# A change to a kernel

A Trainium2 kernel in raw Bass. Each change is traced through the code before it is run; then its result is given, and at the end why.

## The inputs

From the reference program:

~~~python
D_MODEL = 2048
BATCH = 1
SEQ = 512
DEPTH = 1
MIX_WIDTH = D_MODEL
MLSTM_WIDTH = MIX_WIDTH // 2
ATTN_WIDTH = MIX_WIDTH - MLSTM_WIDTH
MLSTM_HEADS = 4
MLSTM_HEAD_DIM = MLSTM_WIDTH // MLSTM_HEADS
MLSTM_CHUNK = 128
CONV_WIDTH = 5
ATTN_HEAD_DIM = 128
ATTN_HEADS = ATTN_WIDTH // ATTN_HEAD_DIM
ATTN_KV_HEADS = 2
ATTN_KV_WIDTH = ATTN_KV_HEADS * ATTN_HEAD_DIM
WINDOW = 128
ATTN_BLOCK = 128
ROPE_THETA = 10000.0
D_FF = -(-(8 * D_MODEL) // (3 * 256)) * 256
N_GATES = 4 * MLSTM_HEADS
IN_PROJ = 4 * MLSTM_WIDTH + N_GATES + ATTN_WIDTH + 2 * ATTN_KV_WIDTH
EPS = 1e-6
NEG_INF = -1e30
kernel_name = 'hymba_mlstm_swa_adaln_block'
_drawn_inputs = setup_inputs
def setup_inputs(seed: int = 0) -> dict:
    key = jax.random.key(seed)
    ks = jax.random.split(key, 20)
    f32 = jnp.float32
    s_d = D_MODEL ** -0.5
    x = jax.random.normal(ks[0], (BATCH, SEQ, D_MODEL), f32)
    c = jax.random.normal(ks[1], (BATCH, D_MODEL), f32)
    positions = (jnp.arange(SEQ, dtype=jnp.int32)[None, :]
                 + jax.random.randint(ks[2], (BATCH, 1), 0, 4096, dtype=jnp.int32))
    w_ada = jax.random.normal(ks[3], (DEPTH, D_MODEL, 6 * D_MODEL), f32) * s_d
    b_ada = 0.02 * jax.random.normal(ks[4], (DEPTH, 6 * D_MODEL), f32)
    g_norm1 = 1.0 + 0.02 * jax.random.normal(ks[5], (DEPTH, D_MODEL), f32)
    g_norm2 = 1.0 + 0.02 * jax.random.normal(ks[6], (DEPTH, D_MODEL), f32)
    w_in = jax.random.normal(ks[7], (DEPTH, D_MODEL, IN_PROJ), f32) * s_d
    f_bias = jnp.linspace(3.0, 6.0, MLSTM_HEADS, dtype=f32)
    zero_b = jnp.zeros((MLSTM_HEADS,), f32)
    base = jnp.concatenate([zero_b, f_bias, zero_b, f_bias])
    b_gates = base[None, :] + 0.1 * jax.random.normal(ks[8], (DEPTH, N_GATES), f32)
    w_conv = jax.random.normal(ks[9], (DEPTH, CONV_WIDTH, 2 * MLSTM_WIDTH), f32) * (CONV_WIDTH ** -0.5)
    b_conv = 0.02 * jax.random.normal(ks[10], (DEPTH, 2 * MLSTM_WIDTH), f32)
    g_mlstm_out = 1.0 + 0.02 * jax.random.normal(ks[11], (DEPTH, MLSTM_WIDTH), f32)
    sink = 0.5 * jax.random.normal(ks[12], (DEPTH, ATTN_HEADS), f32)
    g_attn_out = 1.0 + 0.02 * jax.random.normal(ks[13], (DEPTH, ATTN_WIDTH), f32)
    w_out = jax.random.normal(ks[14], (DEPTH, MIX_WIDTH, D_MODEL), f32) * (MIX_WIDTH ** -0.5)
    w_gate = jax.random.normal(ks[15], (DEPTH, D_MODEL, D_FF), f32) * s_d
    w_up = jax.random.normal(ks[16], (DEPTH, D_MODEL, D_FF), f32) * s_d
    w_down = jax.random.normal(ks[17], (DEPTH, D_FF, D_MODEL), f32) * (D_FF ** -0.5)
    g_final = 1.0 + 0.02 * jax.random.normal(ks[18], (D_MODEL,), f32)
    return {'x': x, 'c': c, 'positions': positions, 'w_ada': w_ada, 'b_ada': b_ada,
            'g_norm1': g_norm1, 'g_norm2': g_norm2, 'w_in': w_in, 'b_gates': b_gates,
            'w_conv': w_conv, 'b_conv': b_conv, 'g_mlstm_out': g_mlstm_out, 'sink': sink,
            'g_attn_out': g_attn_out, 'w_out': w_out, 'w_gate': w_gate, 'w_up': w_up,
            'w_down': w_down, 'g_final': g_final}
def setup_inputs(seed=0):
    import zlib
    import numpy as np
    out = dict(_drawn_inputs(seed))
    spreads = {}
    factors = {'g_norm1': 8.0,
     'g_norm2': 4.296,
     'b_conv': 8.0,
     'g_mlstm_out': 8.0,
     'sink': 8.0,
     'g_attn_out': 6.919,
     'g_final': 2.819}
    for name, (base, spread) in spreads.items():
        noise = np.random.default_rng([zlib.crc32(name.encode()), seed]).standard_normal(out[name].shape)
        drawn = base * np.exp(spread * noise) if base else spread * noise
        out[name] = __import__('jax').numpy.asarray(drawn.astype(out[name].dtype))
    for name, factor in factors.items():
        out[name] = (out[name] * factor).astype(out[name].dtype)
    return out
~~~

## The kernel

This version passes the check below. Parts that the changes do not touch are left out, as marked.

~~~python
from contextlib import ExitStack
import numpy as np
import concourse.bass as bass
from concourse import mybir
F32 = mybir.dt.float32
F32R = mybir.dt.float32r
I32 = mybir.dt.int32
ALU = mybir.AluOpType
ACT = mybir.ActivationFunctionType
AX = mybir.AxisListType
P = 128
D = 2048
S = 512
KT = D // P
TB = S // P
# ... lines 16 to 19 left out
AD = 128
# ... lines 21 to 24 left out
SLOT = 2048
EPS = 1e-6
# ... lines 27 to 37 left out
C_G1, C_G2, C_GF, C_BC, C_GM, C_GA, C_C, C_BA, C_WC, C_END = 0, 16, 32, 48, 64, 72, 80, 96, 192, 272
PAIRS = [(i, j) for i in range(TB) for j in range(i + 1)]
PAIR = {p: n for n, p in enumerate(PAIRS)}
GR = 36
# ... lines 42 to 54 left out
def program(nc, x, c, positions, w_ada, b_ada, g1, g2, w_in, b_gates, w_conv, b_conv, gm, sink, ga,
            w_out, w_gate, w_up, w_down, gf, rope_inv, out):
    ctx = ExitStack()
    with ctx:
# ... lines 59 to 61 left out
        def size(shape):
            n = 4
            for k in shape[1:]:
                n *= k
            return (n + 31) // 32 * 32
# ... lines 67 to 70 left out
        def region(base, names):
            got, off = [], base
            for name, shape, dt in names:
                got.append(at(name, shape, dt, off))
                off += size(shape)
            return got, off
        ident = sb("ident", [P, P])
        mask3 = sb("mask3", [P, 3 * P])
        ones = sb("ones", [P, P])
        cols = sb("cols", [P, C_END])
        modp = sb("modp", [P, 12, KT])
        mod = sb("mod", [P, 6, KT])
# ... lines 83 to 94 left out
        ssq, rsx, halfneg, dd, rr, mv, ve, rs, st6 = (
# ... lines 96 to 98 left out
        wraw = [sb(f"wraw{i}", [P, SLOT]) for i in range(2)]
        whi = [sb(f"whi{i}", [P, SLOT], F32R) for i in range(2)]
        wlo = [sb(f"wlo{i}", [P, SLOT], F32R) for i in range(2)]
# ... lines 102 to 106 left out
        (h_hi, h_lo), _ = region(big, [("h_hi", [P, KT, S], F32R), ("h_lo", [P, KT, S], F32R)])
        (o_hi, o_lo), _ = region(big, [("o_hi", [P, KT, S], F32R), ("o_lo", [P, KT, S], F32R)])
        (f_hi, f_lo), _ = region(big, [("f_hi", [P, KT, S], F32R), ("f_lo", [P, KT, S], F32R)])
        (yout, gfb), _ = region(big, [("yout", [P, TB, D], F32), ("gfb", [P, D], F32)])
        mix = top[0]
        (mT, qk, convin, sigo, vT, V, Pt, Et, bc, md), end1 = region(mix, [
            ("mT", [P, 8, S], F32), ("qk", [P, 4, S], F32), ("convin", [P, 4, S + 4], F32),
            ("sigo", [P, 2, S], F32), ("vT", [P, 2, S], F32), ("V", [P, TB, HD + 1], F32),
            ("Pt", [P, 2, 5, P], F32), ("Et", [P, 5, P], F32), ("bc", [P, 2, S], F32), ("md", [P, 2, P], F32)])
        vT_off = mix + size([P, 8, S]) + size([P, 4, S]) + size([P, 4, S + 4]) + size([P, 2, S])
        (hm,), _ = region(vT_off, [("hm", [P, TB, HD], F32)])
# ... lines 118 to 120 left out
        (stg, posi, ang, kf, ar2, junk), _ = region(big, [
            ("stg", [P, 3, P], F32), ("posi", [P, S], I32), ("ang", [P, S], F32), ("kf", [P, S], F32),
            ("ar2", [P, S], F32), ("junk", [P, D], F32)])
# ... lines 124 to 127 left out
        (aout,), _ = region(mix, [("aout", [P, TB, AH * AD], F32)])
        (sc, pr, prT, sm, ajunk), _ = region(big + 8 * S * 4, [
            ("sc", [P, 2, 3 * P], F32), ("pr", [P, 2, 3 * P], F32), ("prT", [P, 2, 3 * P], F32),
            ("sm", [P, 32, 4], F32), ("ajunk", [P, AH * AD], F32)])
        (xT, xs0, xs1, sqt, ssum), end3 = region(mix, [
# ... lines 133 to 138 stand in the diff
        gs = at("gs", [P, 4, S], F32, araw_off + 8 * S * 4)
        assert max(end0, end1, end2, end3) <= 229344, (top[0], end0, end1, end2, end3)
        ps = [ctx.enter_context(nc.psum_tensor(f"ps{i}", [P, S], F32)) for i in range(8)]
# ... lines 142 to 149 left out
        ada_acc, ada_sum, modp_ok, mod_ok = map(sem, ["ada_acc", "ada_sum", "modp_ok", "mod_ok"])
        hhi_ok, hlo_ok = map(sem, ["hhi_ok", "hlo_ok"])
        w_ld = [sem("w_ld0"), sem("w_ld1")]
        whi_ok, wlo_ok, w_used = map(sem, ["whi_ok", "wlo_ok", "w_used"])
# ... lines 154 to 162 left out
        as_ps, nm_ok, ex_ok, es_ok, pt_ps, pt_sb, pv_ps, ao_ok = map(
            sem, ["as_ps", "nm_ok", "ex_ok", "es_ok", "pt_ps", "pt_sb", "pv_ps", "ao_ok"])
        assq_ok, ams_ok, ars_ok, aon_ok, at_ps, ohi_ok, olo_ok, mhi_ok, mlo_ok = map(
# ... lines 166 to 168 left out
        vhi_ok, vlo_ok, v_used = map(sem, ["vhi_ok", "vlo_ok", "v_used"])
        c_sb, ct_ps, c_add, sq_ok, ssum_ok, ssum0 = map(
            sem, ["c_sb", "ct_ps", "c_add", "sq_ok", "ssum_ok", "ssum0"])
        n_ps, n_ms, n_rs, n_dg, n_bc, n_mul, fhi_ok, flo_ok = map(
            sem, ["n_ps", "n_ms", "n_rs", "n_dg", "n_bc", "n_mul", "fhi_ok", "flo_ok"])
        f_free, sig_ok, ahi_ok, alo_ok = map(sem, ["f_free", "sig_ok", "ahi_ok", "alo_ok"])
        yt_ps, y_sb, gf_ld, y_ok, y_okb, y_out = map(sem, ["yt_ps", "y_sb", "gf_ld", "y_ok", "y_okb", "y_out"])
        dve_chain, pool_chain = map(sem, ["dve_chain", "pool_chain"])
        NB = 45
        NC_, ND = 16, 132
        HALF0 = [(0, 0), (0, 1), (1, 0), (1, 1)]
        ROPE = [convin[:, i, 2:2 + S] for i in range(4)] + [sigo[:, i, :] for i in range(2)] + \
# ... lines 181 to 186 stand in the diff
            return h * 16 + (4 * g + 5 + i)
        def w3(t, k):
            return t[:].rearrange("p (k c) -> p k c", k=k)
        block = ctx.enter_context(nc.Block())
        @block.sync
        def _(sp):
# ... lines 193 to 243 left out
            body(4, lambda g: slice(tail[g], tail[g] + 256), slice(2 * D, 3 * D), 8)
            for j in range(5):
                if j < 4:
                    w_slot((1 + j) % 2, 41 + j, slice(COL_AQ + 512 + (j // 2) * 256, COL_AQ + 768 + (j // 2) * 256), j % 2)
                for i in range(2 if j else 0):
                    ada_slot(i, 40 + 2 * (j - 1) + i, slice(3 * D, 4 * D), 8 + 2 * (j - 1) + i)
            def v_load(par, v, w, krow, col, wait=True):
                if wait:
                    sp.wait_ge(vlo_ok, v - 1)
                sp.dma_start(w3(wraw[par], 4), w[0, krow, col].rearrange("(k p) c -> p k c", p=P))\
                    .then_inc(v_ld[par], 16)
            for v in range(NC_):
                u, ks = v // 4, v % 4
                if v < 2:
# ... lines 258 to 264 stand in the diff
                        sp.wait_ge(ct_ps, u - 1)
                    sp.dma_start(xs[u % 2][:], x[0, :, u * 512:u * 512 + 512].rearrange("(b p) c -> p b c", p=P))\
# ... lines 267 to 290 left out
        def _(pool):
# ... lines 292 to 310 left out
            def body(h, mixing, steps=8, last=NB):
                for j in range(steps):
                    if not isinstance(h, int) or 3 + 8 * h + j < last:
                        lo(3 + 8 * h + j, (1 + j) % 2)
                    if mixing and j == 4:
                        pool.wait_ge(var_ok, h)
                        pool.tensor_tensor(rs, ve, halfneg, ALU.pow).then_inc(rs_ok, 1)
            for s in range(3):
                lo(s, s % 2)
            body(0, False)
            with pool.Fori(1, HEADS) as h:
# ... lines 322 to 344 stand in the diff
            act.wait_ge(cst_ok, 1)
            A(tiny[:, 40:56], cols[:, C_C:C_C + 16], ACT.Sigmoid).then_inc(silu_sig, 1)
            for tb in range(TB):
# ... lines 348 to 350 left out
                A(junk[:], xst[tb % 2][:], ACT.Square, accum_out=ssq[:, tb:tb + 1]).then_inc(ssq_ok, 1)
# ... lines 352 to 367 left out
            for kt in range(KT):
                A(h_hi[:, kt, :], xnT[:, kt, :], ACT.Identity, scale=mod[:, 1, kt:kt + 1],
                  bias=mod[:, 0, kt:kt + 1]).then_inc(hhi_ok, 1)
# ... lines 371 to 391 left out
            def exps(m, i, base):
# ... lines 393 to 395 left out
                for j in range(i + 1):
                    col = PAIR[(i, j)] * GR
                    A(Et[:, j, :], md[:, 0, :] if j == i else bc[:, 0, i * P:(i + 1) * P], ACT.Exp, scale=-1.0,
                      bias=acol[:, bass.ds(m + col, 1)])
                for j in range(i, TB):
                    col = PAIR[(3 - i, 3 - j)] * GR + 32
                    last = A(Et[:, j + 1, :], md[:, 1, :] if j == i else bc[:, 1, i * P:(i + 1) * P], ACT.Exp,
                             scale=-1.0, bias=acol[:, bass.ds(m + col, 1)])
                last.then_inc(e_ok, 1)
            def rot(k):
                if k >= 2:
                    act.wait_ge(rope_ok, k - 1)
                act.wait_ge(proj_sb, (33, 34, 35, 36, 39, 40, 41, 42, 43, 44)[k])
                R = Pt[:, k % 2, 0:4, :].rearrange("p a b -> p (a b)")
                A(R[0:64, :], ROPE[k][64:P, :], ACT.Copy)
                A(R[64:P, :], ROPE[k][0:64, :], ACT.Copy).then_inc(rot_ok, 1)
            def body(h, kind, steps=8):
                mixing = kind in ("head", "tail")
                m = h - 1
                for j in range(steps):
# ... lines 416 to 455 left out
                    if j == 7:
                        act.wait_ge(vtr_ps, h + 1)
                        for i in range(2):
                            A(V[:, 2 * i:2 * i + 2, 0:HD], ps[4 + i][:].rearrange("p (c e) -> p c e", c=2),
                              ACT.Copy).then_inc(v_ok, 1)
# ... lines 461 to 465 left out
                body(h, "head")
            body(4, "tail")
# ... lines 468 to 490 stand in the diff
                if u >= 2:
                    act.wait_ge(pt_ps, u - 1)
                A(pr[:, u % 2, 0:w], sc[:, u % 2, 0:w], ACT.Exp, scale=-1.0, bias=sm[:, u, 0:1],
                  accum_out=sm[:, u, 1:2]).then_inc(ex_ok, 1)
# ... lines 495 to 531 stand in the diff
                    if isinstance(c4, int) and c4 == 0:
                        pass
                    else:
                        act.wait_ge(alo_ok, c4 + (i - 3))
                    A(gs[:, i, :], ps[i][:], ACT.Sigmoid).then_inc(sig_ok, 1)
            def u_unit(uu):
# ... lines 538 to 544 stand in the diff
                    u_unit(1)
                split_step(16, k)
            with act.Fori(0, NCH - 1) as i:
                for k in range(12):
# ... lines 549 to 552 left out
                    split_step(i * 12 + 24, k)
            for k in range(4):
# ... lines 555 to 561 stand in the diff
                A(yout[:, tb, :], yout[:, tb, :], ACT.Copy, scale=rs[:, tb:tb + 1]).then_inc(y_okb, 1)
        @block.vector
        def _(dve):
# ... lines 565 to 567 left out
            V_.tensor_copy(cols[:, 0:C_WC + 80], ps[7][:, 0:C_END]).then_inc(cst_ok, 1)
# ... lines 569 to 580 left out
            def ada_take(n, which, bank):
                dve.wait_ge(ada_sum, n + 1)
                j = 4 * (n % 4) if isinstance(n, int) else None
                V_.tensor_reduce(modp[:, which, j:j + 4], ps[bank][:].rearrange("p (a b) -> p a b", a=4), AX.X, ALU.add)\
                    .then_inc(modp_ok, 1)
# ... lines 586 to 625 left out
            def add_bias(q):
                ch.link(V_.tensor_tensor(mod[:, q, :], modp[:, q, :], modp[:, q + 6, :], ALU.add))
                ch.link(V_.tensor_tensor(mod[:, q, :], mod[:, q, :], cols[:, C_BA + 16 * q:C_BA + 16 * q + 16], ALU.add))
# ... lines 629 to 749 left out
            def mlstm_out(m):
                dve.wait_ge(ht_ps, m + 1)
                dve.wait_ge(proj_sb, m * 8 + 8)
                for d in range(2):
                    last = V_.scalar_tensor_tensor(
# ... lines 755 to 774 left out
            def rope(k):
                dve.wait_ge(rot_ok, k + 1)
                if k == 0:
                    dve.wait_ge(trig_ok, 3)
                R = Pt[:, k % 2, 0:4, :].rearrange("p a b -> p (a b)")
                ch.link(V_.tensor_tensor(ROPE[k], ROPE[k], cosT[:], ALU.mult))
                ch.link(V_.tensor_tensor(R, R, sinT[:], ALU.mult))
                V_.tensor_tensor(ROPE[k], ROPE[k], R, ALU.add).then_inc(rope_ok, 1)
            def ada_b(par, m_base, j, kt, first, cnt):
                dve.wait_ge(ada_ld[2 + par], cnt)
                if first:
                    V_.tensor_scalar(acc[:], araw[par][:], csil[:, kt:kt + 1], None, ALU.mult).then_inc(ada_acc, 1)
                else:
                    dve.wait_ge(ada_acc, m_base + (32 + j))
                    V_.scalar_tensor_tensor(out=acc[:], in0=araw[par][:], scalar=csil[:, kt:kt + 1], in1=acc[:],
                                            op0=ALU.mult, op1=ALU.add).then_inc(ada_acc, 1)
            def body(h, kind, steps=8):
                mixing = kind in ("head", "tail")
                m = h - 1
                for j in range(steps):
# ... lines 795 to 830 left out
                    if kind != "end" and j in (6, 7):
                        which = h + 2 if kind != "tail" else 2 + 6
                        for b in range(2):
                            dve.wait_ge(ada_sum, h * 4 + (17 + 2 * (j - 6) + b))
                            q = 4 * (2 * (j - 6) + b)
                            V_.tensor_reduce(modp[:, bass.ds(which, 1), q:q + 4].rearrange("p a k -> p (a k)"),
                                             ps[6 + b][:].rearrange("p (a b) -> p a b", a=4), AX.X, ALU.add)\
                                .then_inc(modp_ok, 1)
# ... lines 839 to 844 left out
                ch.enter(h, 1, LINKS)
                body(h, "head")
# ... lines 847 to 869 stand in the diff
                w = len(bl) * P
                m0 = (bl[0] - n + 1) * P
# ... lines 872 to 874 left out
                V_.tensor_tensor_reduce(out=sc[:, u % 2, 0:w], in0=ps[u % 2][:, 0:w], in1=mask3[:, m0:m0 + w],
                                        scale=-AD ** -0.5, scalar=nsink[:, hh:hh + 1], op0=ALU.add, op1=ALU.min,
                                        accum_out=sm[:, u, 0:1]).then_inc(nm_ok, 1)
            def head_out(u):
                n, hh = UNITS[u]
                dve.wait_ge(es_ok, u + 1)
# ... lines 881 to 892 stand in the diff
            V_.tensor_scalar(ve, ssq, 1.0 / (AH * AD), EPS, ALU.mult, ALU.add).then_inc(ams_ok, 1)
            dve.wait_ge(ars_ok, 1)
            for n in range(TB):
# ... lines 896 to 944 stand in the diff
                dve.wait_ge(fhi_ok, kt + 1)
                V_.tensor_tensor(f_lo[:, kt, :], hu[:, kt % 2, :], f_hi[:, kt, :].bitcast(F32), ALU.subtract)\
                    .then_inc(flo_ok, 1)
            def g_unit(c4):
                for i in range(4):
                    dve.wait_ge(sig_ok, c4 + (i + 1))
                    V_.tensor_tensor(gs[:, i, :], ps[i][:], gs[:, i, :], ALU.mult).then_inc(f_free, 1)
            def u_unit(v4, uu, c4):
                dve.wait_ge(f_free, uu * 4)
                for i in range(4):
                    dve.wait_ge(v_used, v4 + (i + 1))
                    V_.tensor_tensor(gs[:, i, :], ps[4 + i][:], gs[:, i, :], ALU.mult).then_inc(f_free, 1)
# ... lines 957 to 959 left out
            def d_tile(v4, u, bank, i):
                t = 4 * u + i
# ... lines 962 to 972 stand in the diff
                    u_unit(4 * 23, 1, 0)
                split_step(16, k)
            with dve.Fori(0, NCH - 1) as i:
                for k in range(12):
                    if k == 3:
                        g_unit(i * 4 + 4)
                    if 4 <= k < 8:
                        if k == 4:
                            dve.wait_ge(f_free, i * 24 + 12)
# ... lines 982 to 994 left out
            for u in range(4):
# ... lines 996 to 1002 left out
                if u < 2:
                    split_step(144, u)
# ... lines 1005 to 1011 stand in the diff
                V_.tensor_scalar(yout[:, tb, :], yout[:, tb, :], rs[:, tb:tb + 1], None, ALU.mult).then_inc(y_ok, 1)
        @block.tensor
        def _(pe):
            def mm3(o, w_hi, w_lo, m_hi, m_lo, first, last):
                pe.matmul(o, w_hi, m_hi, start=first, stop=False)
                pe.matmul(o, w_hi, m_lo, start=False, stop=False)
                return pe.matmul(o, w_lo, m_hi, start=False, stop=last)
# ... lines 1019 to 1032 left out
            def ada_turn(hidx, banks, j0=0):
                if j0 == 0:
                    pe.wait_ge(ada_acc, hidx * 8 + 8)
                for b, bank in enumerate(banks):
                    for i in range(4):
                        j = 4 * (j0 + b) + i
                        last = pe.transpose(ps[bank][:, i * P:(i + 1) * P], acc[:, j * P:(j + 1) * P], ident[:])
                    last.then_inc(ada_sum, 1)
# ... lines 1041 to 1075 left out
            def slot(h, j):
                par, g, kk = (1 + j) % 2, j // 2, j % 2
# ... lines 1078 to 1178 left out
            def att_scores(u):
                n, hh = UNITS[u]
                pe.wait_ge(rope_ok, hh + 3)
                if u == 0:
                    pe.wait_ge(proj_sb, 44)
                if u >= 2:
                    pe.wait_ge(nm_ok, u - 1)
                bl = blocks(n)
                pe.matmul(ps[u % 2][:, 0:len(bl) * P], QH[hh][:, n * P:(n + 1) * P],
                          KG[hh // 4][:, bl[0] * P:(bl[-1] + 1) * P], start=True, stop=True).then_inc(as_ps, 1)
# ... lines 1189 to 1198 stand in the diff
                g = hh // 4
                bl = blocks(n)
# ... lines 1201 to 1278 stand in the diff
                    pe.wait_ge(flo_ok, 4 * ks + k + 1)
                    for i in range(4):
                        last = mm3(ps[i][:], w3(whi[ks % 2], 4)[:, k, i * P:(i + 1) * P],
                                   w3(wlo[ks % 2], 4)[:, k, i * P:(i + 1) * P], f_hi[:, 4 * ks + k, :],
                                   f_lo[:, 4 * ks + k, :], ks == 0 and k == 0, ks == 3 and k == 3)
                        if k == 3:
                            last.then_inc(v_used, 1)
            for ks in range(4):
                vslot(ks % 2, 21 + ks, 4, f_hi, f_lo, 4 * ks, ks == 0, ks == 3)
            def unit_free(uu):
                return lambda i: (f_free, uu * 4 + (i - 7))
            with pe.Fori(0, NCH - 1) as i:
                for k in range(4):
                    vslot(k % 2, i * 12 + (25 + k), 0, f_hi, f_lo, 4 * k, k == 0, k == 3,
                          unit_free(i * 6 + 2) if k == 0 else None)
                pe.wait_ge(alo_ok, i * 4 + 4)
                for k in range(4, 8):
                    vslot(k % 2, i * 12 + (25 + k), 4 * ((k + 1) % 2), a_hi, a_lo, 0, True, True, unit_free(i * 6 + (k - 1)))
                for k in range(8, 12):
                    vslot(k % 2, i * 12 + (25 + k), 4, f_hi, f_lo, 4 * (k - 8), k == 8, k == 11,
                          unit_free(i * 6 + 7) if k == 8 else None)
            def turn_y(u):
                for i in range(4):
                    pe.wait_ge(f_free, 4 * 62 + 4 * u + i + 1)
                    for tb in range(TB):
                        last = pe.transpose(ps[4 * (u % 2) + i][:, tb * P:(tb + 1) * P],
                                            xT[:, 4 * u + i, tb * P:(tb + 1) * P], ident[:])
                    last.then_inc(yt_ps, 1)
            pe.wait_ge(alo_ok, 4 * NCH)
            for u in range(4):
                par = u % 2
                pe.wait_ge(vlo_ok, 145 + u)
                for i in range(4):
                    if u < 2:
                        pe.wait_ge(f_free, 4 * (60 + u) + i + 1)
                    else:
                        pe.wait_ge(y_sb, 4 * (u - 2) + i + 1)
                    for k in range(4):
                        last = mm3(ps[4 * (u % 2) + i][:], w3(whi[par], 4)[:, k, i * P:(i + 1) * P],
                                   w3(wlo[par], 4)[:, k, i * P:(i + 1) * P], a_hi[:, k, :], a_lo[:, k, :], k == 0, k == 3)
                    last.then_inc(v_used, 1)
# ... lines 1320 to 1328 stand in the diff
    half = AD // 2
    inv = (10000.0 ** (-np.arange(half) * 2.0 / AD)).astype(np.float32)
# ... lines 1331 to 1352 left out
~~~

## The check

Each version is built for the chip and then run in the instruction-level simulator with its race detector on. The run must end, and the outputs must be finite and agree with the reference within bounds. A version can fail by a data race, a semaphore race, a deadlock, NaN or inf, wrong values, a read of memory that it has not written, or a refusal by the build. The simulator fills memory that was never written with NaN and refuses most reads of bytes that still belong to an earlier tile.

## Change 1, to the kernel above

~~~diff
--- before.py
+++ after.py
@@ -133,6 +133,7 @@
             ("xT", [P, KT, S], F32), ("xs0", [P, TB, S], F32), ("xs1", [P, TB, S], F32),
             ("sqt", [P, 2, S], F32), ("ssum", [P, S], F32)])
         (ht, hu), _ = region(mix + size([P, KT, S]), [("ht", [P, 2, S], F32), ("hu", [P, 2, S], F32)])
+        (sqd,), _ = region(mix + size([P, KT, S]), [("sqd", [P, 4, S], F32)])
         xs = [xs0, xs1]
         a_hi = at("a_hi", [P, 4, S], F32R, araw_off)
         a_lo = at("a_lo", [P, 4, S], F32R, araw_off + 4 * S * 4)
@@ -181,6 +182,11 @@
                [qk[:, i, :] for i in range(4)]
         QH, KG = ROPE[2:], ROPE[:2]
         UNITS = [(n, h) for h in range(AH) for n in range(TB)]
+        M_FROM = 6
+        SUM1, SUM2 = KT - 4, KT - 1
+        SPLIT_AT = (8, 13)
+        def C_BANK(u):
+            return 4 * ((u + 1) % 2)
         def blocks(n):
             return [k for k in (n - 1, n, n + 1) if 0 <= k < TB]
         def tile_done(h, g, i):
@@ -258,7 +264,7 @@
                     sp.wait_ge(wlo_ok, NB)
                 v_load(v % 2, v, w_out, slice(ks * 512, ks * 512 + 512), slice(u * 512, u * 512 + 512), v >= 2)
                 ada_slot(v % 2, 48 + v, slice((4 + v // 8) * D, (5 + v // 8) * D), 8 + v % 8)
-                if ks == 2:
+                if ks == (2 if u else 3):
                     if u < 2:
                         sp.wait_ge(at_ps, 8)
                     else:
@@ -322,23 +328,34 @@
                 body(h, True)
             body(4, True)
             body(5, False, steps=4)
+            for g in range(2):
+                pool.wait_ge(mhi_ok, g + 1)
+                pool.tensor_tensor(o_lo[:, 4 * g:4 * g + 4, :], mT[:, 4 * g:4 * g + 4, :],
+                                   o_hi[:, 4 * g:4 * g + 4, :].bitcast(F32), ALU.subtract).then_inc(mlo_ok, 1)
+            def vlo(v):
+                pool.wait_ge(vhi_ok, v + 1)
+                pool.tensor_tensor(wlo[v % 2][:], wraw[v % 2][:], whi[v % 2][:].bitcast(F32), ALU.subtract)\
+                    .then_inc(vlo_ok, 1)
+            for v in range(3):
+                vlo(v)
             pool.wait_ge(ams_ok, 1)
             pool.tensor_tensor(rs, ve, halfneg, ALU.pow).then_inc(ars_ok, 1)
-            def add_squares(n0, count, start):
+            vlo(3)
+            def add_squares(sq0, ss0, count):
                 for n in range(count):
-                    pool.wait_ge(sq_ok, n0 + n + 1)
+                    pool.wait_ge(sq_ok, sq0 + n + 1)
                     if n == 0:
                         pool.tensor_copy(ssum[:], sqt[:, 0, :]).then_inc(ssum_ok, 1)
                     else:
-                        pool.wait_ge(ssum_ok, n0 + n)
+                        pool.wait_ge(ssum_ok, ss0 + n)
                         pool.tensor_tensor(ssum[:], ssum[:], sqt[:, n % 2, :], ALU.add).then_inc(ssum_ok, 1)
-            def power(k):
-                pool.wait_ge(n_ms, k)
-                pool.tensor_tensor(rs, ve, halfneg, ALU.pow).then_inc(n_rs, 1)
-            add_squares(0, KT, 0)
-            power(1)
-            add_squares(KT, KT, 0)
-            power(2)
+            add_squares(0, 0, SUM1)
+            pool.wait_ge(n_ms, 1)
+            pool.tensor_tensor(sqt[:, 1, :], sqt[:, 0, :], halfneg[:, 0:1].to_broadcast([P, S]), ALU.pow)\
+                .then_inc(n_rs, 1)
+            add_squares(KT, SUM1, SUM2)
+            pool.wait_ge(n_ms, 2)
+            pool.tensor_tensor(rs, ve, halfneg, ALU.pow).then_inc(n_rs, 1)
         @block.scalar
         def _(act):
             A = nc.scalar.activation
@@ -468,23 +485,19 @@
             body(5, "end", steps=4)
             for i in range(2):
                 evac(qk[:, 2 + i, :], 2 + i, tile_done(5, 1, i))
-            rot(8)
-            rot(9)
             act.wait_ge(w_used, 2 * NB)
-            for g in range(2):
+            def m_high(g):
                 A(o_hi[:, 4 * g:4 * g + 4, :], mT[:, 4 * g:4 * g + 4, :], ACT.Copy).then_inc(mhi_ok, 1)
             def vhi(v, par, cnt, base=None):
                 act.wait_ge(v_ld[par], cnt)
                 A(whi[par][:], wraw[par][:], ACT.Copy).then_inc(vhi_ok, 1)
-            vhi(0, 0, 16)
-            vhi(1, 1, 16)
             def pt_copy(u):
                 n, _ = UNITS[u]
                 w = len(blocks(n)) * P
                 act.wait_ge(pt_ps, u + 1)
                 if u >= 2:
                     act.wait_ge(pv_ps, u - 1)
-                A(prT[:, u % 2, 0:w], ps[2 + u % 2][:, 0:w], ACT.Copy).then_inc(pt_sb, 1)
+                A(prT[:, u % 2, 0:w], ps[2][:, 0:w], ACT.Copy).then_inc(pt_sb, 1)
             for u, (n, hh) in enumerate(UNITS):
                 w = len(blocks(n)) * P
                 act.wait_ge(nm_ok, u + 1)
@@ -495,37 +508,54 @@
                 A(sm[:, u, 2:3], sinkb[:, hh:hh + 1], ACT.Exp, bias=sm[:, u, 0:1]).then_inc(es_ok, 1)
                 if u >= 1:
                     pt_copy(u - 1)
+                if u in (0, 1):
+                    m_high(u)
+                elif u in (2, 4):
+                    vhi(u // 2 - 1, u // 2 - 1, 16)
+                elif u in (6, 7):
+                    rot(u + 2)
+                elif u == M_FROM + 18:
+                    act.wait_ge(v_used, 4)
+                    vhi(2, 0, 32)
             pt_copy(31)
             for n in range(TB):
                 act.wait_ge(ao_ok, 29 + n)
                 if n:
                     act.wait_ge(assq_ok, n)
                 A(ajunk[:], aout[:, n, :], ACT.Square, accum_out=ssq[:, n:n + 1]).then_inc(assq_ok, 1)
+            act.wait_ge(v_used, 8)
+            vhi(3, 1, 32)
             for k in range(8):
                 act.wait_ge(at_ps, k + 1)
-                A(o_hi[:, 8 + k, :], ps[k][:], ACT.Copy, scale=cols[:, C_GA + k:C_GA + k + 1]).then_inc(ohi_ok, 1)
-            def squares(n0, n, ready, count):
+                A(o_hi[:, 8 + k, :], ps[k % 4][:], ACT.Copy, scale=cols[:, C_GA + k:C_GA + k + 1]).then_inc(ohi_ok, 1)
+            def squares(ss0, summed, n, ready, count):
                 act.wait_ge(ready, count)
-                if n >= 2:
-                    act.wait_ge(ssum_ok, n0 + n - 1)
-                A(sqt[:, n % 2, :], xT[:, n, :], ACT.Square).then_inc(sq_ok, 1)
-            for v in range(NC_):
+                if n >= summed:
+                    dst = sqd[:, n - summed, :]
+                else:
+                    if n >= 2:
+                        act.wait_ge(ssum_ok, ss0 + n - 1)
+                    dst = sqt[:, n % 2, :]
+                A(dst, xT[:, n, :], ACT.Square).then_inc(sq_ok, 1)
+            for v in range(2, NC_):
                 act.wait_ge(v_used, 4 * v + 4)
                 vhi(v + 2, v % 2, 16 * (v // 2 + 2))
                 if v % 4 == 2 and v >= 4:
                     for i in range(4):
-                        squares(0, 4 * (v // 4 - 1) + i, c_add, 4 * (v // 4 - 1) + i + 1)
+                        squares(0, SUM1, 4 * (v // 4 - 1) + i, c_add, 4 * (v // 4 - 1) + i + 1)
             for i in range(4):
-                squares(0, 12 + i, c_add, 13 + i)
-            for kt in range(KT):
-                act.wait_ge(n_mul, kt + 1)
-                A(f_hi[:, kt, :], ht[:, kt % 2, :], ACT.Identity, scale=mod[:, 4, kt:kt + 1],
-                  bias=mod[:, 3, kt:kt + 1]).then_inc(fhi_ok, 1)
+                squares(0, SUM1, 12 + i, c_add, 13 + i)
             def split_step(vb, k):
                 act.wait_ge(v_used, vb * 4 + (4 * k + 4))
                 par = k % 2
                 act.wait_ge(v_ld[par], vb * 8 + 16 * (k // 2 + 2))
                 A(whi[par][:], wraw[par][:], ACT.Copy).then_inc(vhi_ok, 1)
+            for kt in range(KT):
+                if kt in SPLIT_AT:
+                    split_step(16, SPLIT_AT.index(kt))
+                act.wait_ge(n_mul, kt + 1)
+                A(f_hi[:, kt, :], ht[:, kt % 2, :], ACT.Identity, scale=mod[:, 4, kt:kt + 1],
+                  bias=mod[:, 3, kt:kt + 1]).then_inc(fhi_ok, 1)
             def g_unit(v4, c4):
                 for i in range(4):
                     act.wait_ge(v_used, v4 + (i + 1))
@@ -538,7 +568,7 @@
                 for i in range(4):
                     act.wait_ge(f_free, uu * 4 + (i + 1))
                     A(a_hi[:, i, :], gs[:, i, :], ACT.Copy).then_inc(ahi_ok, 1)
-            for k in range(8):
+            for k in range(2, 8):
                 if k == 3:
                     g_unit(4 * 19, 0)
                 if k == 7:
@@ -555,7 +585,7 @@
                 if k < 2:
                     split_step(144, k)
                 for i in range(4):
-                    squares(KT, 4 * k + i, f_free, 4 * 62 + 4 * k + i + 1)
+                    squares(SUM1, SUM2, 4 * k + i, f_free, 4 * 62 + 4 * k + i + 1)
             act.wait_ge(n_rs, 2)
             act.wait_ge(y_sb, KT)
             for tb in range(2, TB):
@@ -847,23 +877,11 @@
             ch.leave(HEADS - 1)
             body(4, "tail")
             body(5, "end", steps=4)
-            dve.wait_ge(w_used, 2 * NB)
-            for g in range(2):
-                dve.wait_ge(mhi_ok, g + 1)
-                V_.tensor_tensor(o_lo[:, 4 * g:4 * g + 4, :], mT[:, 4 * g:4 * g + 4, :],
-                                 o_hi[:, 4 * g:4 * g + 4, :].bitcast(F32), ALU.subtract).then_inc(mlo_ok, 1)
-            rope(8)
-            rope(9)
-            dve.wait_ge(modp_ok, 40)
-            add_bias(2)
             ch.link(V_.tensor_scalar(nsink[:], sinkb[:], -1.0, None, ALU.mult))
             def vlo(v_hi, par):
                 dve.wait_ge(vhi_ok, v_hi)
                 V_.tensor_tensor(wlo[par][:], wraw[par][:], whi[par][:].bitcast(F32), ALU.subtract)\
                     .then_inc(vlo_ok, 1)
-            vlo(1, 0)
-            vlo(2, 1)
-            dve.wait_ge(mlo_ok, 2)
             def softmax_in(u):
                 n, hh = UNITS[u]
                 bl = blocks(n)
@@ -881,12 +899,22 @@
                 ch.link(V_.tensor_tensor(sm[:, u, 3:4], sm[:, u, 1:2], sm[:, u, 2:3], ALU.add))
                 ch.link(V_.reciprocal(sm[:, u, 3:4], sm[:, u, 3:4]))
                 dve.wait_ge(pv_ps, u + 1)
-                V_.tensor_scalar(aout[:, n, hh * AD:(hh + 1) * AD], ps[4 + u % 2][:, 0:AD], sm[:, u, 3:4], None,
+                if hh == 0 and n == 0:
+                    dve.wait_ge(mlo_ok, 2)
+                V_.tensor_scalar(aout[:, n, hh * AD:(hh + 1) * AD], ps[3][:, 0:AD], sm[:, u, 3:4], None,
                                  ALU.mult).then_inc(ao_ok, 1)
             for u in range(32):
                 softmax_in(u)
                 if u >= 2:
                     head_out(u - 2)
+                if u == 3:
+                    dve.wait_ge(modp_ok, 40)
+                    add_bias(2)
+                elif u in (9, 10):
+                    rope(u - 1)
+                elif u in (12, 16, 20, 24):
+                    v = u // 4 - 3
+                    ada_b(v % 2, 48, v, 8 + v, v == 0, 16 * (8 + 24 + v // 2 + 1))
             head_out(30)
             head_out(31)
             dve.wait_ge(assq_ok, TB)
@@ -896,49 +924,50 @@
                 V_.tensor_scalar(aout[:, n, :], aout[:, n, :], rs[:, n:n + 1], None, ALU.mult).then_inc(aon_ok, 1)
             for k in range(8):
                 dve.wait_ge(ohi_ok, k + 1)
-                V_.scalar_tensor_tensor(out=o_lo[:, 8 + k, :], in0=ps[k][:], scalar=cols[:, C_GA + k:C_GA + k + 1],
+                V_.scalar_tensor_tensor(out=o_lo[:, 8 + k, :], in0=ps[k % 4][:], scalar=cols[:, C_GA + k:C_GA + k + 1],
                                         in1=o_hi[:, 8 + k, :].bitcast(F32), op0=ALU.mult, op1=ALU.subtract)\
                     .then_inc(olo_ok, 1)
             def add_x(u):
                 dve.wait_ge(ct_ps, u + 1)
                 for i in range(4):
-                    V_.tensor_tensor(xT[:, 4 * u + i, :], xT[:, 4 * u + i, :], ps[4 * (u % 2) + i][:], ALU.add)\
+                    V_.tensor_tensor(xT[:, 4 * u + i, :], xT[:, 4 * u + i, :], ps[C_BANK(u) + i][:], ALU.add)\
                         .then_inc(c_add, 1)
-            for v in range(NC_):
+            for v in range(2, NC_):
                 u = v // 4
-                ada_b(v % 2, 48, v, 8 + v % 8, v % 8 == 0, 16 * (8 + 24 + v // 2 + 1))
+                if v >= 4:
+                    ada_b(v % 2, 48, v, 8 + v % 8, v % 8 == 0, 16 * (8 + 24 + v // 2 + 1))
                 if v == 7:
                     for b in range(4):
-                        ada_take(40 + b, 4 + 6, b)
+                        ada_take(40 + b, 4 + 6, 4 + b)
                 if v % 4 == 2 and v >= 4:
                     add_x(u - 1)
                 if v % 4 == 3:
                     for i in range(4):
                         dve.wait_ge(v_used, 4 * v + i + 1)
-                        V_.tensor_scalar(xT[:, 4 * u + i, :], ps[4 * (u % 2) + i][:], mod[:, 2, 4 * u + i:4 * u + i + 1],
+                        V_.tensor_scalar(xT[:, 4 * u + i, :], ps[C_BANK(u) + i][:], mod[:, 2, 4 * u + i:4 * u + i + 1],
                                          None, ALU.mult).then_inc(c_sb, 1)
                 vlo(v + 3, v % 2)
+            for b in range(4):
+                ada_take(44 + b, 5 + 6, 4 + b)
             dve.wait_ge(c_sb, 16)
             add_x(3)
-            for b in range(4):
-                ada_take(44 + b, 5 + 6, b)
             dve.wait_ge(modp_ok, 48)
             for q in (3, 4, 5):
                 add_bias(q)
             ch.link(scale_gain(4, C_G2))
-            def inv_rms():
-                V_.tensor_scalar(ve, ps[6][:, 0:4], 1.0 / D, EPS, ALU.mult, ALU.add).then_inc(n_ms, 1)
             dve.wait_ge(n_ps, 1)
-            inv_rms()
+            V_.tensor_scalar(sqt[:, 0, :], ps[7][:], 1.0 / D, EPS, ALU.mult, ALU.add).then_inc(n_ms, 1)
             dve.wait_ge(n_rs, 1)
-            for tb in range(TB):
-                last = V_.tensor_scalar(sqt[:, 0, tb * P:(tb + 1) * P], ident[:], rs[:, tb:tb + 1], None, ALU.mult)
-            last.then_inc(n_dg, 1)
-            dve.wait_ge(n_bc, 1)
+            def split_step(vb, k):
+                dve.wait_ge(vhi_ok, vb + (k + 3))
+                V_.tensor_tensor(wlo[k % 2][:], wraw[k % 2][:], whi[k % 2][:].bitcast(F32), ALU.subtract)\
+                    .then_inc(vlo_ok, 1)
             for kt in range(KT):
+                if kt in SPLIT_AT:
+                    split_step(16, SPLIT_AT.index(kt))
                 if kt >= 2:
                     dve.wait_ge(fhi_ok, kt - 1)
-                V_.tensor_tensor(ht[:, kt % 2, :], xT[:, kt, :], ps[7][:], ALU.mult).then_inc(n_mul, 1)
+                V_.tensor_tensor(ht[:, kt % 2, :], xT[:, kt, :], sqt[:, 1, :], ALU.mult).then_inc(n_mul, 1)
                 dve.wait_ge(n_mul, kt + 1)
                 ch.link(V_.tensor_scalar(hu[:, kt % 2, :], ht[:, kt % 2, :], mod[:, 4, kt:kt + 1],
                                          mod[:, 3, kt:kt + 1], ALU.mult, ALU.add))
@@ -962,11 +991,7 @@
                 dve.wait_ge(v_used, v4 + (i + 1))
                 V_.scalar_tensor_tensor(out=xT[:, t, :], in0=ps[bank + i][:], scalar=mod[:, 5, t:t + 1],
                                         in1=xT[:, t, :], op0=ALU.mult, op1=ALU.add).then_inc(f_free, 1)
-            def split_step(vb, k):
-                dve.wait_ge(vhi_ok, vb + (k + 3))
-                V_.tensor_tensor(wlo[k % 2][:], wraw[k % 2][:], whi[k % 2][:].bitcast(F32), ALU.subtract)\
-                    .then_inc(vlo_ok, 1)
-            for k in range(8):
+            for k in range(2, 8):
                 if k == 3:
                     g_unit(0)
                 if k == 7:
@@ -1005,7 +1030,7 @@
             for k in range(4):
                 y_tile(3, k)
             dve.wait_ge(n_ps, 2)
-            inv_rms()
+            V_.tensor_scalar(ve, ps[6][:, 0:4], 1.0 / D, EPS, ALU.mult, ALU.add).then_inc(n_ms, 1)
             dve.wait_ge(n_rs, 2)
             dve.wait_ge(y_sb, KT)
             for tb in range(2):
@@ -1189,10 +1214,10 @@
             def att_turn(u):
                 n, hh = UNITS[u]
                 pe.wait_ge(ex_ok, u + 1)
-                if u >= 2:
-                    pe.wait_ge(pt_sb, u - 1)
+                if u >= 1:
+                    pe.wait_ge(pt_sb, u)
                 for b in range(len(blocks(n))):
-                    last = pe.transpose(ps[2 + u % 2][:, b * P:(b + 1) * P], pr[:, u % 2, b * P:(b + 1) * P], ident[:])
+                    last = pe.transpose(ps[2][:, b * P:(b + 1) * P], pr[:, u % 2, b * P:(b + 1) * P], ident[:])
                 last.then_inc(pt_ps, 1)
             def att_values(u):
                 n, hh = UNITS[u]
@@ -1201,78 +1226,96 @@
                 pe.wait_ge(pt_sb, u + 1)
                 if u == 0:
                     pe.wait_ge(v_ok, 10)
-                if u >= 2:
-                    pe.wait_ge(ao_ok, u - 1)
+                else:
+                    pe.wait_ge(ao_ok, u)
                 for b, k in enumerate(bl):
-                    last = pe.matmul(ps[4 + u % 2][:, 0:AD], prT[:, u % 2, b * P:(b + 1) * P],
+                    last = pe.matmul(ps[3][:, 0:AD], prT[:, u % 2, b * P:(b + 1) * P],
                                      V[:, k, g * AD:(g + 1) * AD], start=(b == 0), stop=(b == len(bl) - 1))
                 last.then_inc(pv_ps, 1)
+            def m_piece(n):
+                v, i, k = n // 16, n // 4 % 4, n % 4
+                if n == 0:
+                    pe.wait_ge(mlo_ok, 2)
+                    pe.wait_ge(modp_ok, 40)
+                if n % 16 == 0:
+                    pe.wait_ge(vlo_ok, v + 1)
+                last = mm3(ps[C_BANK(0) + i][:], w3(whi[v], 4)[:, k, i * P:(i + 1) * P],
+                           w3(wlo[v], 4)[:, k, i * P:(i + 1) * P], o_hi[:, 4 * v + k, :], o_lo[:, 4 * v + k, :],
+                           v == 0 and k == 0, False)
+                if k == 3:
+                    last.then_inc(v_used, 1)
             att_scores(0)
+            att_scores(1)
+            piece = 0
             for u in range(32):
-                if u + 1 < 32:
-                    att_scores(u + 1)
                 att_turn(u)
+                if u + 2 < 32:
+                    att_scores(u + 2)
+                if u >= M_FROM:
+                    m_piece(piece)
+                    piece += 1
                 if u >= 1:
                     att_values(u - 1)
             att_values(31)
+            while piece < 32:
+                m_piece(piece)
+                piece += 1
             pe.wait_ge(ao_ok, 32)
             pe.wait_ge(aon_ok, TB)
-            pe.wait_ge(modp_ok, 40)
             for k in range(8):
+                if k >= 4:
+                    pe.wait_ge(olo_ok, k - 3)
                 for n in range(TB):
-                    last = pe.transpose(ps[k][:, n * P:(n + 1) * P], aout[:, n, k * P:(k + 1) * P], ident[:])
+                    last = pe.transpose(ps[k % 4][:, n * P:(n + 1) * P], aout[:, n, k * P:(k + 1) * P], ident[:])
                 last.then_inc(at_ps, 1)
             def turn_x(u):
                 pe.wait_ge(xs_ld[u % 2], 16 * (u // 2 + 1))
                 pe.wait_ge(c_sb, 4 * (u + 1))
                 for i in range(4):
                     for tb in range(TB):
-                        last = pe.transpose(ps[4 * (u % 2) + i][:, tb * P:(tb + 1) * P],
+                        last = pe.transpose(ps[C_BANK(u) + i][:, tb * P:(tb + 1) * P],
                                             xs[u % 2][:, tb, i * P:(i + 1) * P], ident[:])
                 last.then_inc(ct_ps, 1)
-            def vslot(par, split, o, m_hi, m_lo, k0, first, last_, bank_free=None):
+            def vslot(par, split, o, m_hi, m_lo, k0, first, last_, bank_free=None, tile_ready=None):
                 pe.wait_ge(vlo_ok, split)
                 for i in range(4):
                     if bank_free is not None:
                         pe.wait_ge(*bank_free(i))
                     for k in range(4):
+                        if tile_ready is not None and i == 0:
+                            pe.wait_ge(*tile_ready(k))
                         last = mm3(ps[o + i][:], w3(whi[par], 4)[:, k, i * P:(i + 1) * P],
                                    w3(wlo[par], 4)[:, k, i * P:(i + 1) * P], m_hi[:, k0 + k, :], m_lo[:, k0 + k, :],
                                    first and k == 0, last_ and k == 3)
                     last.then_inc(v_used, 1)
-            pe.wait_ge(mlo_ok, 2)
-            for v in range(NC_):
+            for v in range(2, NC_):
                 u, ks = v // 4, v % 4
-                if ks == 2 and u == 0:
-                    pe.wait_ge(olo_ok, 8)
-                free = None
-                if ks == 0 and u < 2:
-                    free = lambda i, u=u: (olo_ok, 4 * u + i + 1)
+                free = ready = None
+                if u == 0:
+                    ready = lambda k, v=v: (olo_ok, 4 * (v - 2) + k + 1)
+                elif ks == 0 and u == 1:
+                    free = lambda i: (olo_ok, 4 + i + 1)
                 elif ks == 0:
                     free = lambda i, u=u: (c_add, 4 * (u - 2) + i + 1)
                     if u == 2:
                         pe.wait_ge(modp_ok, 44)
-                vslot(v % 2, v + 1, 4 * (u % 2), o_hi, o_lo, 4 * ks, ks == 0, ks == 3, free)
+                vslot(v % 2, v + 1, C_BANK(u), o_hi, o_lo, 4 * ks, ks == 0, ks == 3, free, ready)
                 if ks == 1 and u:
                     turn_x(u - 1)
                 if v == 7:
                     pe.wait_ge(c_add, 4)
-                    ada_turn(10, (0, 1, 2, 3))
+                    ada_turn(10, (4, 5, 6, 7))
             pe.wait_ge(c_add, 12)
+            ada_turn(11, (4, 5, 6, 7))
             turn_x(3)
-            ada_turn(11, (0, 1, 2, 3))
-            def sum_columns(k):
-                pe.wait_ge(ssum_ok, KT * k)
-                for tb in range(TB):
-                    last = pe.matmul(ps[6][:, tb:tb + 1], ssum[:, tb * P:(tb + 1) * P], ones[:, 0:1], start=True, stop=True)
-                last.then_inc(n_ps, 1)
+            pe.wait_ge(modp_ok, 48)
+            pe.wait_ge(ssum_ok, SUM1)
+            pe.matmul(ps[7][:], ones[:], ssum[:], start=True, stop=False)
+            for n in range(SUM1, KT):
+                pe.wait_ge(sq_ok, n + 1)
+                last = pe.matmul(ps[7][:], ones[:], sqd[:, n - SUM1, :], start=False, stop=n == KT - 1)
+            last.then_inc(n_ps, 1)
             pe.wait_ge(c_add, 16)
-            sum_columns(1)
-            pe.wait_ge(n_dg, 1)
-            for tb in range(TB):
-                last = pe.matmul(ps[7][:, tb * P:(tb + 1) * P], ones[:], sqt[:, 0, tb * P:(tb + 1) * P], start=True, stop=True)
-            last.then_inc(n_bc, 1)
-            pe.wait_ge(modp_ok, 48)
             for ks in range(4):
                 pe.wait_ge(vlo_ok, 17 + ks)
                 for k in range(4):
@@ -1320,9 +1363,14 @@
                     if i == 1 and u:
                         turn_y(u - 1)
             turn_y(3)
-            pe.wait_ge(y_sb, 12)
             pe.wait_ge(y_sb, 15)
-            sum_columns(2)
+            pe.wait_ge(ssum_ok, SUM1 + SUM2)
+            pe.wait_ge(sq_ok, 2 * KT)
+            for tb in range(TB):
+                parts = [ssum[:, tb * P:(tb + 1) * P]] + [sqd[:, n, tb * P:(tb + 1) * P] for n in range(KT - SUM2)]
+                for n, part in enumerate(parts):
+                    last = pe.matmul(ps[6][:, tb:tb + 1], part, ones[:, 0:1], start=(n == 0), stop=(n == KT - SUM2))
+            last.then_inc(n_ps, 1)
 _INS = ["x", "c", "positions", "w_ada", "b_ada", "g_norm1", "g_norm2", "w_in", "b_gates", "w_conv", "b_conv",
         "g_mlstm_out", "sink", "g_attn_out", "w_out", "w_gate", "w_up", "w_down", "g_final"]
 def rope_constants():
~~~

### Trace

**Step 1. Hunks in order.**
- `sqd` [P,4,S] is laid over `ht`/`hu`, which share bytes with `xs0`.
- Constants `M_FROM=6`, `SUM1=12`, `SUM2=15`, `SPLIT_AT=(8,13)`; `C_BANK(u)` gives banks 4..7 for even u, 0..3 for odd.
- Sync: the first `xs` load moves from v=2 to v=3.
- Pool: takes `o_lo` 0..7 (`mlo_ok`), and `vlo(0..3)` (`vlo_ok`); `ars_ok` stands between vlo(2) and vlo(3); sums are cut to 12 and 15 squares; the first power is [P,S] into `sqt[:,1]`.
- ACT: `m_high`, `vhi(0..3)`, `rot(8)`, `rot(9)` go in or after the attention loop; `prT` comes from bank 2; `o_hi` 8..15 from banks k%4; late squares go to `sqd`; split steps move into the kt loop.
- DVE: `o_lo` and vlo(0..3) leave; ropes, `add_bias(2)` and `ada_b` 0..3 enter attention; the v loop starts at 2; normalisation reads bank 7 and `sqt[:,1]`.
- PE: turns use bank 2, values bank 3; 32 `m_piece` calls use banks 4..7; slots start at 2; column sums change.

**Step 2. `mT`, `o_lo`, `aout`.** ACT reads `mT` in `m_high(0)` and `m_high(1)` at u=0,1, after `nm_ok`, which DVE raises after its `mT` work. Pool waits `mhi_ok` g+1. `aout` overlays `mT`, and its first write, head_out(0) at DVE trip 2, sits behind `dve.wait_ge(mlo_ok, 2)`. ACT reaches m_high(1) with nm_ok 2 and pt_ps 1, neither of which needs head_out(0), so no cycle. `o_hi` 0..7 ends at big+16384, where `sc` begins; the score buffers end at 16384+13824, below `o_lo` at 32768.

**Step 3. Attention banks.** att_turn(u) overwrites bank 2 after `pt_sb` u, hence after copy u-1. att_values(u) overwrites bank 3 after `ao_ok` u. Scores u+2 use bank u%2 after `nm_ok` u+1, just the reader of scores u. Trip 0: turn 0, scores 2. Trip 15: turn 15, scores 17, piece 9, values 14. Trip 31: turn 31, no scores, piece 25, values 30. DVE's head_out(u-2) needs values u-2 from PE trip u-1, which needs only softmax u-1. No cycle there. Ropes 8 and 9 come at DVE trips 9,10; first need is scores(24) at PE trip 22.

**Step 4. Pieces.** n=0 starts bank 4; n=4,8,12 start banks 5,6,7, each start once. n=16..31 are v=1 and add without start. `v_used` rises at k=3, four per slot, 8 in all. Earlier ada and V readers of banks 4..7 are covered by `modp_ok` 40 and `v_ok` 10. vhi(2) at ACT trip 24 waits v_used 4, raised by piece 15 at PE trip 21. vhi(3) waits v_used 8, raised by pieces 26..31 after att_values(31); these do not wait for anything later on ACT.

**Step 5. Loads and ada.** v_load(2) and v_load(3) need `vlo_ok` 1 and 2, from Pool. `ada_b` at trips 12,16,20,24 waits 16*33, 16*33, 16*34, 16*34 on its parity. The `xs` load at v=3 waits `at_ps` 8 and stands behind ada slot 51, so it does not block that slot. `V` and `aout` are finished by then.

**Step 6. Who increments `vlo_ok`?** Pool gives the four increments for slots 0..3. DVE's first one is now loop v=2: `vlo(v + 3, v % 2)`, that is `vhi_ok` 5 and slot 4. Can DVE's increment arrive before Pool's for slot 3? Pool's vlo(3) waits vhi_ok 4 and writes `wlo[1]`. DVE's vlo waits vhi_ok 5, and ACT raises that after:
- v_used 12, from PE slot 2, whose split wait is `vlo_ok` 3, with olo waits from ACT and DVE;
- v_ld[0] 48, from v_load(4), which waits `vlo_ok` v-1 = 3. The sync queue before it has waits for vlo_ok 2 and at_ps 8.

None of these needs vlo(3) to have finished. `ars_ok` is raised before vlo(3), so it carries no completion either. `whi[0]`, rewritten by vhi(4), is not what vlo(3) reads. DVE trip v=2 has no `ada_b`, add or c_sb before its vlo.

**Step 7. What that permits.** PE slot 3 calls `pe.wait_ge(vlo_ok, 4)`. With Pool's three and DVE's one, the count is 4 while `wlo[1]` may still be in writing. v_load(5) also waits vlo_ok 4 before overwriting `wraw[1]`, which vlo(3) reads. The architecture page of the Trainium skill says that the engines run in parallel and synchronise only through semaphores, so one engine's program order does not help the other. In likely timing Pool has a long lead, since slot 2 holds 48 matmuls between, so values would probably survive. The order is nevertheless unproved, and the same wait can be met by increments of two engines.

**Step 8. Later `vlo_ok` values.** DVE's second increment waits vhi_ok 6, from v_used 16, which is PE slot 3, itself behind the doubtful wait. From there only DVE increments, Pool's fourth apart. The fault comes from one crossing, from Pool's increments to DVE's.

**Step 9. Attention transposes.** k=4 reuses bank 0 after `olo_ok` 1; DVE's olo follows ACT's ohi, so both readers are done. Slot 2 waits olo 1..4, slot 3 5..8, and slot 4 in banks 0..3 waits olo 5..8. turn_x(0) writes banks 4..7 after c_sb 4; ada_turn(10) follows c_add 4; slot 8 waits modp_ok 44. Closed by those waits.

**Step 10. First norm.** Squares 0..11 go to `sqt`; 12..15 to `sqd`, after c_add 13..16, long after turn_x(2) read `xs0`. Bank 7 is free after modp_ok 48. PE waits ssum_ok 12 and sq_ok 13..16. DVE writes `sqt[:,0]` after n_ps 1, Pool writes `sqt[:,1]` after n_ms 1, and `ht` overwrites `sqd` after n_rs 1. The [P,1] broadcast input is in SBUF, legal for Pool. Every partition of bank 7 gets the column total.

**Step 11. Split and last norm.** At kt=8, v_used 68 needs flo_ok 4; at kt=13, 72 needs 8; both are earlier tiles, so no cycle. The second sum reaches ssum_ok 27 and sq_ok 32, with tile 15 in `sqd[:,0]`: start at n=0, stop at n=1.

**Step 12. Weighing.** Dataflow, banks and waits otherwise hold. The forecast is that the detector objects to `vlo_ok` at 4, where Pool's fourth and DVE's first increments are unordered. A data race on `wlo[1]` or `wraw[1]` would be the same fault's consequence. A pass remains possible if only the observed timing matters.

Verdict before the run: it fails with a semaphore race (chance of passing: 24 in 100).

### Result

The version failed with a semaphore race.

~~~text
SemaphoreRace: DVE (I-3707) increments semaphore 184:vlo_ok from 4 to 5 and is not ordered after SP (I-464)'s wait for it >= 4, which can be met by Pool (I-766) (incremented it to 4) and also by this update: on hardware the wait may pass after either.
~~~

## Trying a fix

Steps 6 and 7 found it: SP (I-464)'s wait for vlo_ok >= 4, likely v_load(5), admits Pool (I-766)'s fourth increment or DVE (I-3707)'s first. DVE must wait for Pool's four before its first; PE slot 3's wait for 4 is cured too.

~~~diff
--- before.py
+++ after.py
@@ -928,4 +928,5 @@
                                         in1=o_hi[:, 8 + k, :].bitcast(F32), op0=ALU.mult, op1=ALU.subtract)\
                     .then_inc(olo_ok, 1)
+            dve.wait_ge(vlo_ok, 4)
             def add_x(u):
                 dve.wait_ge(ct_ps, u + 1)
~~~

Only Pool can bring vlo_ok to 4 now, and every DVE increment follows those four, so the waits of SP and PE for 4 or less become unambiguous. Pool's vlo(3) needs ams_ok 1 and vhi_ok 4, both raised by work that does not depend on DVE passing the new wait, so no cycle is added. What remains is a second fault hidden behind this one, perhaps in the first norm or in left-out lines. Chance of passing: 83 in 100.

The patched version passed the check.

The pass confirms that `dve.wait_ge(vlo_ok, 4)` removes the race and adds no deadlock; the patched version was not run on a chip. PE's wait for 4 was named in no message, so its cure is read from the code. The patch cures the fault. It gives up only an overlap of DVE's slot 4 with Pool's `vlo(3)`. A separate semaphore for Pool's four splits, with the waits of SP and PE changed to match, should serve too.

## Why change 1 failed

The message rests on this rule: a wait must not be open to a second increment that is unordered against it and against the increments that it counts. Before the change, DVE made every `vlo_ok` increment in its own order. A chip could be harmed: `wraw[1]` could be overwritten while Pool reads it, and PE could read an unfinished `wlo[1]`. With Pool's probable lead, damage would likely be rare, which was not measured.

The trace in hindsight. The forecast was right. Step 6 decided it, by following `vhi_ok` 5 back to `vlo_ok` 3. Step 7 named `v_load(5)`, the likely SP wait of the message, beside PE's wait for 4.

Step 3 is false in "which needs only softmax u-1". `att_values(u-2)` also waits `ao_ok` u-2, raised by `head_out(u-3)`, and from PE trip 6 `m_piece` adds waits such as `mlo_ok` 2 and `modp_ok` 40. Its finding of no cycle survives.

Step 2's "after its `mT` work" and step 4's "Earlier ada and V readers" rest partly on left-out lines. The result settles the doubt over the two increments; damage to `wlo[1]` or `wraw[1]` was not shown by a run. The patched version leaves the rest of the change as it was, and it passed.

To carry over. When part of a counted sequence moves to another engine but keeps its semaphore, trace the last increment of the engine that counts first against the first increment of the engine that takes over. If nothing orders the second after the first, a wait for the crossing count is safe if the second is ordered after that wait.
